# A change to a kernel

A Trainium2 kernel in raw Bass. Each change is traced through the code before it is run; then its result is given, and at the end why.

## The inputs

From the reference program:

~~~python
D_MODEL = 1024
BATCH = 1
SEQ = 512
DEPTH = 2
CTX_LEN = 256
GRID_W = 64
HA = 8
DH_A = 64
DV_A = 2 * DH_A
D_A = HA * DV_A
ROPE_BASE = 10000.0
Q_BLOCK = 128
F_GROUPS = 4
F_GROUP_W = 128
D_F = F_GROUPS * F_GROUP_W
HC = 8
HS_C = 64
D_C = HC * HS_C
LORA_W = 64
LORA_A = 64
LORA_G = 128
D_CS = 2 * D_C + 2 * LORA_W + 2 * LORA_A
D_CO = D_C + LORA_G
N_BRANCH = 3
D_FF = 2816
CONV_W = 3
LN_EPS = 1e-5
GN_EPS = HS_C * 1e-5
HEAD_NORM_EPS = 1e-5
IN_GROUPS = (('q', HA * 2 * DH_A), ('k', HA * 2 * DH_A), ('v', D_A), ('f', D_F),
             ('cs', D_CS), ('co', D_CO), ('gate', N_BRANCH * D_MODEL))
D_IN = 2 * HA * 2 * DH_A + D_A + D_F + D_CS + D_CO + N_BRANCH * D_MODEL
kernel_name = 'hybrid_diffattn_fnet_rwkv7_prefix_block'
_drawn_inputs = setup_inputs
def setup_inputs(seed: int = 0) -> dict:
    key = jax.random.key(seed)
    ks = iter(jax.random.split(key, 40))
    f32 = jnp.float32
    L, D = DEPTH, D_MODEL
    beta = (8.0 * DEPTH) ** -0.25
    def nrm(shape, scale):
        return scale * jax.random.normal(next(ks), shape, f32)
    def unif(shape, lo, hi):
        return jax.random.uniform(next(ks), shape, f32, lo, hi)
    return {
        'x': nrm((BATCH, SEQ, D), 1.0),
        'c': nrm((BATCH, D), 1.0),
        'ctx': nrm((BATCH, CTX_LEN, D), 1.0),
        'c_ctx': nrm((D,), 1.0),
        'ada_w': nrm((L, D, 6 * D), 0.5 * D ** -0.5),
        'ada_b': nrm((L, 6 * D), 0.01),
        'w_in': nrm((L, D, D_IN), D ** -0.5),
        'lam_qk': nrm((L, 4, DH_A), 0.1),
        'subln_g': 1.0 + nrm((L, DV_A), 0.02),
        'tshift_mu': unif((L, 2, D_CS + D_CO), 0.0, 0.5),
        'rw_w0': unif((L, 2, D_C), -5.0, 0.0),
        'rw_w2': nrm((L, 2, LORA_W, D_C), 0.5 * LORA_W ** -0.5),
        'rw_a0': nrm((L, 2, D_C), 0.5),
        'rw_a2': nrm((L, 2, LORA_A, D_C), 0.5 * LORA_A ** -0.5),
        'rw_g2': nrm((L, LORA_G, D_C), LORA_G ** -0.5),
        'rw_kk': 1.0 + nrm((L, D_C), 0.1),
        'rw_ka': 1.0 + nrm((L, D_C), 0.1),
        'rw_rk': nrm((L, HC, HS_C), 0.1),
        'rw_lnw': 1.0 + nrm((L, D_C), 0.02),
        'rw_lnb': nrm((L, D_C), 0.02),
        'w_pa': nrm((L, D_A, D), D_A ** -0.5),
        'w_pf': nrm((L, D_F, D), D_F ** -0.5),
        'w_pc': nrm((L, D_C, D), D_C ** -0.5),
        'w_o': nrm((L, D, D), beta * D ** -0.5),
        'ln1_g': 1.0 + nrm((L, D), 0.02),
        'ln1_b': nrm((L, D), 0.02),
        'ffn_up': nrm((L, D, 2 * D_FF), D ** -0.5),
        'ffn_conv': nrm((L, CONV_W, D_FF), CONV_W ** -0.5),
        'ffn_conv_b': nrm((L, D_FF), 0.02),
        'ffn_down': nrm((L, D_FF, D), beta * D_FF ** -0.5),
        'ln2_g': 1.0 + nrm((L, D), 0.02),
        'ln2_b': nrm((L, D), 0.02),
    }
def setup_inputs(seed=0):
    import zlib
    import numpy as np
    out = dict(_drawn_inputs(seed))
    spreads = {}
    factors = {'ctx': 3.386,
     'ada_b': 8.0,
     'lam_qk': 8.0,
     'subln_g': 43.045,
     'rw_w2': 8.0,
     'rw_a0': 6.398,
     'rw_a2': 7.756,
     'rw_kk': 8.0,
     'rw_ka': 6.442,
     'rw_rk': 3.454,
     'rw_lnw': 64.0,
     'rw_lnb': 52.939,
     'ffn_conv_b': 21.412}
    for name, (base, spread) in spreads.items():
        noise = np.random.default_rng([zlib.crc32(name.encode()), seed]).standard_normal(out[name].shape)
        drawn = base * np.exp(spread * noise) if base else spread * noise
        out[name] = __import__('jax').numpy.asarray(drawn.astype(out[name].dtype))
    for name, factor in factors.items():
        out[name] = (out[name] * factor).astype(out[name].dtype)
    return out
~~~

## The kernel

This version passes the check below. Parts that the changes do not touch are left out, as marked.

~~~python
import math
from contextlib import ExitStack, contextmanager
import numpy as np
import concourse.bass as bass
from concourse import mybir
F32 = mybir.dt.float32
I32 = mybir.dt.int32
F32R = mybir.dt.float32r
ALU = mybir.AluOpType
ACT = mybir.ActivationFunctionType
AX = mybir.AxisListType
P = 128
D_MODEL, SEQ, CTX_LEN, DEPTH, GRID_W = 1024, 512, 256, 2, 64
TOK = SEQ + CTX_LEN
# ... lines 15 to 22 left out
CTILES = D_C // P
# ... lines 24 to 35 left out
C = 64
GCOL = CTILES * P
# ... lines 38 to 43 left out
LEVELS = (1, 2, 4, 8, 16, 32)
(M_ID, M_LO, M_UP, M_LOI, M_UPI, M_LO1, M_UP1) = range(7)
def tables():
# ... lines 47 to 58 left out
    lv = [low(b) for b in LEVELS[1:]] + [low(b).T for b in LEVELS[1:]]
# ... lines 60 to 82 left out
    def sem(name):
        if name not in sems:
            sems[name] = nc.alloc_semaphore(nc.get_next_instruction_name() + "_" + name)
        return sems[name]
# ... lines 87 to 91 left out
def bc(ap, n, axis=1):
    v = ap.unsqueeze(axis)
    shape = list(v.shape)
    shape[axis] = n
    return v.to_broadcast(shape)
def program(nc, A, out):
    with ExitStack() as top:
        def sb(scope, name, shape, dt=F32):
            return scope.enter_context(nc.sbuf_tensor(nc.get_next_instruction_name() + "_" + name, shape, dt))
        ps = top.enter_context(nc.psum_tensor("ps", [P, 4096], F32))
        bank = lambda b, n=512, o=0: ps[:, b * 512 + o:b * 512 + o + n]
# ... lines 103 to 151 left out
        def ada_add(dve, sem, u, l, m, b):
# ... lines 153 to 156 left out
            dve.tensor_tensor(o, i, bc(bias, 2, 3), ALU.add).then_inc(sem("ada_add"), 1)
# ... lines 158 to 161 left out
        with ExitStack() as sc, stage(nc) as (block, sem):
            rows = [sb(sc, f"rows{i}", [P, P]) for i in range(2 * DEPTH)]
# ... lines 164 to 206 left out
            def _(pe):
                pe.wait_ge(sem("rows_in"), 16 * len(row_src))
                pe.wait_ge(sem("const_in"), 48)
                for i, src in enumerate(rows):
                    n = (PA, PB)[i % 2]["end"]
                    pe.transpose(bank(i, n), src[0:n, :], ident[0:n, 0:n]).then_inc(sem("columns"), 1)
# ... lines 213 to 220 left out
            def _(dve):
# ... lines 222 to 226 left out
                for i in range(2 * DEPTH):
                    dst, n = (pa, pb)[i % 2][i // 2], (PA, PB)[i % 2]["end"]
                    dve.wait_ge(sem("columns"), i + 1)
                    dve.tensor_copy(dst[:, :], bank(i, n)).then_inc(sem("dve"), 1)
# ... lines 231 to 255 left out
        def split_hi(act, sem, rings, n, kt=KT):
# ... lines 257 to 260 left out
            act.activation(rings[1][:, n % n_split, 0:kt, :], rings[0][:, n % n_raw, 0:kt, :], ACT.Copy).then_inc(sem("w_hi"), 1)
        def split_lo(eng, sem, rings, n, kt=KT):
# ... lines 263 to 343 left out
        def rwkv_inputs(l, h, rings, last):
# ... lines 345 to 349 left out
            with ExitStack() as s2, stage(nc) as (block, sem):
# ... lines 351 to 355 left out
                lo = sb(s2, "lora_out", [P, 2, 2, TOK])
# ... lines 357 to 364 left out
                side = ps[:, 2048:2048 + TOK]
# ... lines 366 to 374 left out
                def _(sp):
# ... lines 376 to 381 left out
                    def store_lora(m):
                        sp.wait_ge(sem("lora"), 2 * m + 2)
                        sp.dma_start(sg_d[:, m // 4, :, m % 4, :], lo[:, m % 2, :, :]).then_inc(sem(f"lo_out{m % 2}"), 16)
# ... lines 385 to 425 left out
                def _(pe):
                    def beside(p):
# ... lines 428 to 486 left out
                def _(act):
                    def beside(p):
# ... lines 489 to 498 left out
                        if SUMS.get(p) == CTILES - 1:
                            act.wait_ge(sem("kk_ss"), 1)
                            act.activation(inv[:, :], side[0:HC, :], ACT.Sqrt).then_inc(sem("norm"), 1)
# ... lines 502 to 530 left out
                def _(dve):
                    def normed(t):
                        dve.wait_ge(sem("spread"), t + 1)
                        dve.scalar_tensor_tensor(kk[:, t, :], kf[:, t, :], col("kk", t), side, ALU.mult, ALU.mult).then_inc(sem("kk_done"), 1)
# ... lines 535 to 563 left out
        def rwkv_scan(l, s2, h, rings, o_w, last):
            G = [P, GCOL]
            two = lambda name: [sb(s2, f"{name}{d}", G) for d in range(2)]
            masks = sb(s2, "masks", [P, 7, C])
            lvm = sb(s2, "lvmasks", [P, 10, C], I32)
            reset = sb(s2, "reset", [P, GCOL])
# ... lines 570 to 573 left out
            Kttm, NAT, T, TT, Y, MT = ([spare[:, (2 * i + d) * GCOL:(2 * i + d + 1) * GCOL] for d in range(2)] for i in range(6))
            MV, U, W2s = Y, T, NAT
            sg, Lr, EN, a, Bh, Bp = (two(n) for n in ("sg", "Lr", "EN", "a", "Bh", "Bp"))
# ... lines 577 to 582 left out
            kd, Kt, rk = kI, kkI, a
            raw = lambda s: rings[0][:, (s + o_w) % 3]
            hi, lo = (lambda s, i=i: rings[i][:, (s + o_w) % 2] for i in (1, 2))
# ... lines 586 to 601 left out
            pieces = [(s, w) for s, (_, _, widths) in enumerate(slots) for w in widths]
            ends = [sum(p <= s for p, _ in pieces) for s in range(len(slots))]
            parts = []
            for i, (s, w) in enumerate(pieces):
                parts += [(i, s, w, range(0, 4)), (i, s, w, range(4, 8))] if w == BOTH[0] else [(i, s, w, range(8))]
            points = ["prod0", "turn0", "prod1", "turn1"] + [f"{k}{n}" for n in range(5) for k in ("Y", "off", "offT")]
            points += ["W1", "W2", "U0", "S0", "U1", "S1", "end"]
            wanted = ["prod0", "prod1", "W1", "W2", "U0", "S0", "U1", "S1"] + [f"Y{n}" for n in range(5)] + [f"offT{n}" for n in range(5)]
# ... lines 610 to 612 left out
            span, first = {("first", 0): (0, n_first)}, n_first
            for g in range(N_G):
                for p in points:
                    n = wanted[:share[g]].count(p)
                    span[p, g] = (first, first + n)
                    first += n
            assert first == len(parts)
            slot_group = [min(g for g in range(N_G) if span["end", g][1] >= [n for n, q in enumerate(parts) if q[1] == s][-1] + 1)
                          for s in range(len(slots))]
            turned = [s for s, (j, _, _) in enumerate(slots) if J_Q <= j < N_PROJ]
            paired = lambda w: w.rearrange("p k (c a w r) -> p (k c) w a r", c=2, a=2, w=2)
# ... lines 624 to 629 stand in the diff
            side = lambda ap, n_lv, odd: ap.rearrange("p (n w b) -> p n w b", w=2, b=LEVELS[n_lv + 1])[:, :, odd, :]
            state_of = lambda g, q: S[(2 * g + q) % 3]
            with stage(nc) as (block, sem):
                @block.sync
                def _(sp):
                    def load(s):
                        c = slots[s][1]
                        if s >= 5:
                            sp.wait_ge(sem("w_lo"), s - 4)
                        sp.dma_start(raw(s), w_src[:, :, c:c + P]).then_inc(sem(f"w_in{s % 3}"), 16)
                    def inputs(g):
                        for d in range(2):
                            r = slice(at[g][d], at[g][d] + P)
# ... lines 643 to 667 left out
                    sp.dma_start(lvm[:, :, :], A["lvmasks"]).then_inc(sem("const"), 16)
                    inputs(0)
                    sp.dma_start(rope[:, :, :], A["rope"]).then_inc(sem("rope"), 16)
                    def put_rotated(s):
                        sp.wait_ge(sem("rot"), turned.index(s) + 1)
                        sp.dma_start(rot_d[slots[s][0] - J_Q], rs[turned.index(s) % 2][:, :]).then_inc(sem("rot_out"), 16)
                    g_now, n_in = 0, 0
                    for s, (j, _, widths) in enumerate(slots):
# ... lines 676 to 702 left out
                def _(pool):
                    def split(s):
                        pool.wait_ge(sem("w_hi"), s - 1)
                        if s in turned:
                            for v in range(2):
                                m = pool.tensor_tensor(halves(lo(s))[:, :, v], paired(raw(s))[:, :, v],
                                                       halves(hi(s))[:, :, v].bitcast(F32), ALU.subtract)
                            m.then_inc(sem("w_lo"), 1)
                        else:
                            pool.tensor_tensor(lo(s), raw(s), hi(s).bitcast(F32), ALU.subtract).then_inc(sem("w_lo"), 1)
                    def rotate(s):
                        n = turned.index(s)
# ... lines 715 to 731 left out
                def _(pe):
                    def fill(point, g):
                        for i, s, (c0, n_c), ks in parts[span[point, g][0]:span[point, g][1]]:
                            if ks[0] == 0:
                                if s >= 2:
                                    pe.wait_ge(sem("w_lo"), s - 1)
                                if i >= 2:
                                    pe.wait_ge(sem("result"), i - 1)
                                    if pieces[i - 2][0] in turned:
                                        pe.wait_ge(sem("shifted"), turned.index(pieces[i - 2][0]) + 1)
                            whi, wlo = hi(s), lo(s)
                            for k in ks:
                                for v, (w, hv) in enumerate(((whi, h[0]), (whi, h[1]), (wlo, h[0]))):
                                    m = pe.matmul(bank(6 + i % 2, n_c), w[:, k, :], hv[:, k, c0:c0 + n_c],
# ... lines 746 to 748 left out
                    fill("first", 0)
                    for g in range(N_G):
                        want_y, R = want[g], rI[g % 2]
                        for d in range(2):
                            pe.wait_ge(sem("fm"), before(n_fm, g, d) + n_fm[g])
                            if d:
                                pe.wait_ge(sem("tm"), 8 * g + 4)
                            elif g:
                                pe.wait_ge(sem("S"), 2 * g)
# ... lines 758 to 773 stand in the diff
                            if d:
                                pe.wait_ge(sem("prod"), before(n_pr, g, d))
                            if want_y:
                                product(4, 0, EN[d], R[d])
                            product(4, 256, Bh[d], Kt[d])
                            fill(f"prod{d}", g)
                            pe.wait_ge(sem(f"v{d}"), 16 * (g + 1))
                            pe.wait_ge(sem("prod"), before(n_pr, g, d) + n_pr[g])
                            for b, src in ((0, Kt[d]), (1, Bp[d]), (2, Lr[d]), (3, vI[d])):
                                for t in range(CTILES):
                                    m = pe.transpose(bank(b, P, t * P), src[:, t * P:(t + 1) * P], ident[:, :])
                                m.then_inc(sem("tmm"), 1)
                            fill(f"turn{d}", g)
                        def diag(b, stat, mov, name):
                            for hh, t in HT:
                                for i in range(2):
                                    c0 = hc(hh, t)
# ... lines 791 to 831 stand in the diff
                            for hh, t in HT:
                                for i in range(2):
                                    m = pe.matmul(ps[rows(i), d * 512 + hc(hh, t):d * 512 + hc(hh, t) + C],
                                                  MT[d][rows(i), hc(hh, t):hc(hh, t) + C],
                                                  Vtm[d][rows(i), tc(t, hh):tc(t, hh) + C], start=True, stop=True)
                            m.then_inc(sem("MVmm"), 1)
                        for d in range(2):
                            pe.wait_ge(sem(f"T{d}"), 6 * g + 6)
                        for d in range(2):
                            if d:
                                pe.wait_ge(sem("W1"), 2 * g + d)
                            for t in range(CTILES):
                                for i in range(2):
                                    for hh in range(2):
                                        m = pe.matmul(ps[rows(hh), (2 + i) * 512 + t * C:(2 + i) * 512 + (t + 1) * C],
                                                      Kttm[d][rows(i), tc(t, hh):tc(t, hh) + C],
                                                      TT[d][rows(i), hc(hh, t):hc(hh, t) + C], start=True, stop=True)
# ... lines 849 to 851 left out
                        for d in range(2):
                            pe.wait_ge(sem("MV"), 2 * g + d + 1)
                            diag(4 + d, TT[d], MV[d], "W2mm")
                        fill("W2", g)
                        for q in range(2):
# ... lines 857 to 863 left out
                            for t in range(CTILES):
                                for d in range(2):
                                    i = chunk_of(d, q)
                                    for hh in range(2):
                                        m = pe.matmul(ps[rows(i), hh * 512 + t * C:hh * 512 + (t + 1) * C],
                                                      W1T[d][rows(hh), tc(t, i):tc(t, i) + C],
                                                      S_q[rows(hh), (d * CTILES + t) * C:(d * CTILES + t + 1) * C], start=True, stop=True)
                            m.then_inc(sem("Umm"), 1)
                            state = lambda d, hh, t: ps[rows(hh), (2 + d) * 512 + t * C:(2 + d) * 512 + (t + 1) * C]
                            for t in range(CTILES):
                                for d in range(2):
                                    i = chunk_of(d, q)
                                    for hh in range(2):
                                        pe.matmul(state(d, hh, t), Ktm[d][rows(i), tc(t, hh):tc(t, hh) + C],
                                                  Vtm[d][rows(i), tc(t, hh):tc(t, hh) + C], start=t == 0, stop=False,
# ... lines 879 to 881 left out
                            for t in range(CTILES):
                                for d in range(2):
                                    i = chunk_of(d, q)
                                    for hh in range(2):
                                        m = pe.matmul(state(d, hh, t), Btm[d][rows(i), tc(t, hh):tc(t, hh) + C],
                                                      U[q][rows(i), hc(hh, t):hc(hh, t) + C], start=False, stop=True,
# ... lines 888 to 891 left out
                        if want_y:
                            for d in range(2):
                                for t in range(CTILES):
                                    for i in range(2):
                                        q = chunk_of(d, i)
                                        for hh in range(2):
                                            m = pe.matmul(ps[rows(hh), (4 + d) * 512 + tc(t, i):(4 + d) * 512 + tc(t, i) + C],
                                                          state_of(g, q)[rows(hh), (d * CTILES + t) * C:(d * CTILES + t + 1) * C],
# ... lines 900 to 902 left out
                            for d in range(2):
# ... lines 904 to 906 left out
                                for t in range(CTILES):
                                    for i in range(2):
                                        for hh in range(2):
                                            c0 = hc(hh, t)
                                            pe.matmul(out(i, hh, t), Vtm[d][rows(i), tc(t, hh):tc(t, hh) + C], QK[d][rows(i), c0:c0 + C],
                                                      start=t == 0, stop=False, skip_group_check=True)
                                for t in range(CTILES):
                                    for i in range(2):
                                        q = chunk_of(d, i)
                                        for hh in range(2):
                                            c0 = hc(hh, t)
                                            m = pe.matmul(out(i, hh, t), U[q][rows(i), c0:c0 + C], QB[d][rows(i), c0:c0 + C],
# ... lines 919 to 924 left out
                def _(act):
                    def copy_pieces(g, *points):
                        for p in points:
                            for i, s, (c0, n_c), ks in parts[span[p, g][0]:span[p, g][1]]:
                                if ks[-1] == KT - 1:
                                    if s >= 2:
                                        act.wait_ge(sem(f"stored{s % 2}"), 16 * (s // 2))
                                    if s - 2 in turned:
                                        act.wait_ge(sem("rot"), turned.index(s - 2) + 1)
                                    act.wait_ge(sem("piece"), i + 1)
                                    act.activation(res[:, s % 2, c0:c0 + n_c], bank(6 + i % 2, n_c), ACT.Copy,
                                                   scale=DH_A ** -0.5 if J_Q <= slots[s][0] < J_K else 1.0).then_inc(sem("result"), 1)
                                    if s in turned and c0 == 0:
                                        n = turned.index(s)
                                        if n >= 2:
                                            act.wait_ge(sem("rot_out"), 16 * (n - 1))
                                        for b in range(4):
                                            m = act.activation(rs[n % 2][32 * b:32 * b + 32, :], ps[32 * (b ^ 1):32 * (b ^ 1) + 32, (6 + i % 2) * 512:(7 + i % 2) * 512],
                                                               ACT.Copy, scale=DH_A ** -0.5 if slots[s][0] < J_K else 1.0)
                                        m.then_inc(sem("shifted"), 1)
                                    if i + 1 == ends[s] and s + 2 < len(slots):
# ... lines 946 to 948 left out
                                        if s + 2 in turned:
                                            for v in range(2):
                                                m = act.activation(halves(w_out)[:, :, v], paired(w_in)[:, :, v], ACT.Copy)
                                        else:
                                            m = act.activation(w_out, w_in, ACT.Copy)
# ... lines 954 to 970 left out
                    copy_pieces(0, "first")
                    for g in range(N_G):
                        for d in range(2):
                            for n_tm, (b, dst) in enumerate(((0, Kttm), (1, Btm), (2, Ktm), (3, Vtm))):
                                act.wait_ge(sem("tmm"), 8 * g + 4 * d + n_tm + 1)
                                act.activation(dst[d][:, :], bank(b), ACT.Copy).then_inc(sem("tm"), 1)
                            copy_pieces(g, f"prod{d}", f"turn{d}")
                        for n_lv in range(5):
                            for d in range(2):
# ... lines 980 to 986 stand in the diff
                        for d in range(2):
                            act.wait_ge(sem("MVmm"), 2 * g + d + 1)
                            act.activation(MV[d][:, :], bank(d), ACT.Copy).then_inc(sem("MV"), 1)
                        copy_pieces(g, "W1")
                        for d in range(2):
                            act.wait_ge(sem("W2mm"), 2 * g + d + 1)
                            for q in range(2):
                                r = rows(chunk_of(d, q))
                                act.activation(W2s[q][r, :], ps[r, (4 + d) * 512:(5 + d) * 512], ACT.Copy).then_inc(sem("W2"), 1)
# ... lines 996 to 998 left out
                        if want[g]:
                            for d in range(2):
# ... lines 1001 to 1003 left out
                                act.activation(yo[d][:, :], bank(4 + d), ACT.Copy).then_inc(sem("YR"), 1)
                        copy_pieces(g, "S1", "end")
                @block.vector
                def _(dve):
                    def sums(g, d):
                        n = 2 * g + d
                        rev = slice(None, None, -1) if d else slice(None)
# ... lines 1011 to 1023 left out
                        dve.scalar_tensor_tensor(g3(Bp[d][:, :]), g3(a[d][:, :]), -1.0, bc(pa[l][:, PA["ka"]:PA["ka"] + 4], P, 2),
# ... lines 1025 to 1030 left out
                    def scaled(g, d):
# ... lines 1032 to 1034 left out
                        dve.tensor_tensor(Kt[d][:, :], kkI[d][:, :], Lx[:, :], ALU.mult).then_inc(sem("fm"), 1)
                        dve.wait_ge(sem("exp"), 4 * n + 2)
                        dve.tensor_tensor(Bh[d][:, :], a[d][:, :], EN[d][:, :], ALU.mult).then_inc(sem("fm"), 1)
# ... lines 1038 to 1049 left out
                    dve.memset(reset[:, :], 1.0).then_inc(sem("one"), 1)
                    dve.wait_ge(sem("one"), 1)
                    dve.memset(g8(reset[:, :])[:, :, 0:1], 0.0).then_inc(sem("one"), 1)
                    dve.wait_ge(sem("one"), 2)
# ... lines 1054 to 1057 left out
                    for g in range(N_G):
                        want_y = want[g]
                        for d in range(2):
                            pv = lambda b, o: ps[:, b * 512:(b + 2) * 512].rearrange("p (h c) -> p h c", h=2)[:, :, o:o + 256]\
# ... lines 1062 to 1068 left out
                            dve.tensor_tensor(o4(NAT[d][:, :]), pv(0, 0), mk(strict), ALU.mult).then_inc(sem("prod"), 1)
                            dve.tensor_tensor(o4(T[d][:, :]), pv(0, 256), mk(lo1), ALU.mult).then_inc(sem("prod"), 1)
                            dve.wait_ge(sem("pmm"), n_p + (4 if want_y else 3))
                            dve.tensor_tensor(o4(MT[d][:, :]), pv(2, 0), mk(strict), ALU.mult).then_inc(sem("prod"), 1)
                            if want_y:
                                dve.tensor_tensor(o4(QB[d][:, :]), pv(2, 256), mk(incl), ALU.mult).then_inc(sem("prod"), 1)
                                dve.wait_ge(sem("pmm"), n_p + n_pr[g])
                                dve.tensor_tensor(o4(QK[d][:, :]), pv(4, 0), mk(incl), ALU.mult).then_inc(sem("prod"), 1)
                            dve.wait_ge(sem("pmm"), n_p + n_pr[g])
                            dve.tensor_tensor(o4(TT[d][:, :]), pv(4, 256), mk(up1), ALU.mult).then_inc(sem("prod"), 1)
                            m8 = lambda m: masks[:, m, :].unsqueeze(1).to_broadcast([P, 8, C])
                            dve.wait_ge(sem("prod"), n_p + n_pr[g])
                            dve.tensor_tensor(g8(T[d][:, :]), g8(T[d][:, :]), m8(M_ID), ALU.add)
                            dve.tensor_tensor(g8(TT[d][:, :]), g8(TT[d][:, :]), m8(M_ID), ALU.add).then_inc(sem(f"T{d}"), 1)
                        for n_lv in range(5):
                            for d in range(2):
                                lo, up = (n_lv, 5 + n_lv) if d == 0 else (5 + n_lv, n_lv)
                                b = LEVELS[n_lv + 1]
                                s8 = lambda ap, odd: ap.rearrange("p (g n w b) -> p g n w b", g=8, w=2, b=b)[:, :, :, odd, :]
# ... lines 1088 to 1096 stand in the diff
                                elif n_lv == 3:
                                    scaled(g + 1, 0)
                                elif n_lv == 4:
                                    sums(g + 1, 1)
                        for d in range(2):
                            dve.wait_ge(sem("W1mm"), 2 * g + d + 1)
                            dve.tensor_copy(W1T[d][:, :].rearrange("p (t i c) -> p i t c", t=CTILES, i=2),
                                            ps[:, 1024:2048].rearrange("p (i c) -> p i c", i=2)[:, :, 0:256]
                                            .rearrange("p i (t c) -> p i t c", t=CTILES)).then_inc(sem("W1"), 1)
                        half = lambda b: ps[:, b * 512:(b + 2) * 512].rearrange("p (b c) -> p b c", b=2)[:, :, 0:256]
                        for q in range(2):
# ... lines 1108 to 1118 left out
                            dve.tensor_tensor(S_n[:, :].rearrange("p (g v) -> p g v", v=C),
                                              S_q[:, :].rearrange("p (g v) -> p g v", v=C),
                                              bc(PC[:, g % 2, q].rearrange("p d t -> p (d t)"), C, 2), ALU.mult).then_inc(sem("SP"), 1)
# ... lines 1122 to 1138 left out
        def attention(l, oq, sm, ss, rings, last):
# ... lines 1140 to 1144 left out
            score = lambda n, c, w, o=0: ps[:, ((2 * n + c) % 3) * 1024 + o:((2 * n + c) % 3) * 1024 + o + w]
            aT_ps = lambda a, b: ps[:, 3072 + a:3072 + b]
            o_ps = bank(7, P, 384)
            n_keys = lambda u: TOK if u < LT else CTX_LEN
            k_tiles = lambda u: range(NT) if u < LT else range(LT, NT)
            with ExitStack() as sc, stage(nc) as (block, sem):
# ... lines 1151 to 1246 left out
                def _(act):
                    def v_copy(j):
                        act.wait_ge(sem("v_mm"), j + 1)
                        act.activation(vt[:, j % 2, :, :].rearrange("p t d -> p (t d)"), aT_ps(0, TOK), ACT.Copy).then_inc(sem("vt"), 1)
# ... lines 1251 to 1261 left out
                    for n, (j, u) in enumerate(units):
# ... lines 1263 to 1268 left out
                        act.activation(at[:, n % 2, 0:w], aT_ps(0, w), ACT.Copy).then_inc(sem("aT"), 1)
# ... lines 1270 to 1327 left out
        def merge_pa(l, oq, sm, ss, oc, y, rings, last):
# ... lines 1329 to 1336 left out
            with ExitStack() as sc, stage(nc) as (block, sem):
# ... lines 1338 to 1394 left out
                def _(pe):
# ... lines 1396 to 1399 left out
                    def beside(p):
# ... lines 1401 to 1445 left out
                def _(act):
                    def beside(p):
# ... lines 1448 to 1458 left out
                        if p in GATE:
# ... lines 1460 to 1463 left out
                            act.activation(gs[:, t % 2, 0:n_tok], pA, ACT.Copy).then_inc(sem("gs"), 1)
# ... lines 1465 to 1467 left out
                    def split(j):
# ... lines 1469 to 1472 left out
                        act.activation(whi(j)[:, 0:kt, :], rings[0][:, j % 3, 0:kt, :], ACT.Copy).then_inc(sem("w_hi"), 1)
                    act.wait_ge(sem("h_ms"), 1)
                    act.activation(rr[:, :], rr[:, :], ACT.Sqrt).then_inc(sem("h_std"), 1)
                    for k in range(HA):
                        act.wait_ge(sem("h_T"), k + 1)
                        act.activation(pair[0][:, k, 0:n_tok], pT(k), ACT.Copy, scale=subln[l][:, :]).then_inc(sem("o_hi"), 1)
# ... lines 1479 to 1489 left out
                def _(dve):
                    def beside(p):
# ... lines 1492 to 1518 left out
                    def even(k):
                        dve.tensor_tensor(head(k), head(k), bc(rr[:, k * nq:(k + 1) * nq], P, 2), ALU.mult).then_inc(sem("h_on"), 1)
# ... lines 1521 to 1571 left out
        def close(l, oc, y, rings, last):
# ... lines 1573 to 1582 left out
            FINAL = N - KT // 2
            KEPT = F_GROUPS * n_tok // (KT * P)
# ... lines 1585 to 1587 left out
            with ExitStack() as s2, stage(nc) as (block, sem):
# ... lines 1589 to 1592 left out
                hi, lo = (lambda n, i=i: kept_pair(n)[i - 1] if FINAL <= n < FINAL + KEPT else rings[i][:, (n + KT) % 2] for i in (1, 2))
# ... lines 1594 to 1608 left out
                yp = [sb(s2, f"y_{i}", [P, KT, n_tok], F32R) for i in ("lo", "hi")][::-1]
# ... lines 1610 to 1740 left out
                def _(act):
                    def split(n):
                        act.wait_ge(sem(f"w_in{n % 3}"), 16 * (n // 3 + (n % 3 == 2)))
                        act.wait_ge(sem("w_used"), pair_free(n))
                        act.activation(hi(n)[:, 0:kt_of(n), :], raw(n)[:, 0:kt_of(n), :], ACT.Copy).then_inc(sem("w_hi"), 1)
                    for k in range(CTILES):
                        act.activation(ocp[0][:, k, :], oc[:, k, 0:n_tok], ACT.Copy).then_inc(sem("oc_hi"), 1)
                    for n in range(N):
# ... lines 1749 to 1754 left out
                        for h in range(2):
                            kind, j, _ = dft_at.get((n, h), ("", 0, 0))
                            if kind == "of":
                                act.wait_ge(sem("ofmm"), j + 1)
                                act.activation(ofp[0][:, j, :], of_ps, ACT.Copy).then_inc(sem("of_hi"), 1)
                        if KT <= n < M:
                            act.wait_ge(sem("ysum"), n + 1)
                            act.activation(yp[0][:, n - KT, :], y[:, n - KT, 0:n_tok], ACT.Copy).then_inc(sem("y_hi"), 1)
# ... lines 1763 to 1780 left out
                def _(dve):
                    def transformed(step):
                        kind, j, i = step
                        if kind == "z":
# ... lines 1785 to 1788 left out
                            dve.tensor_copy(z[:, j % 2, 2 * i:2 * i + 2, :].rearrange("p a b -> p (a b)"), bank(4 + c % 2)).then_inc(sem("z"), 1)
# ... lines 1790 to 1863 left out
        def ffn(l, h, last):
# ... lines 1865 to 1885 left out
            FINAL = N - 2 * KL
# ... lines 1887 to 1911 left out
            with ExitStack() as s2, stage(nc) as (block, sem):
# ... lines 1913 to 1928 left out
                up = A["ffn_up"][l].rearrange("(k p) n -> p k n", p=P)
# ... lines 1930 to 1940 left out
                def _(sp):
                    for g, (kind, a, i) in enumerate(slots):
                        if g - 3 in by_dve:
                            sp.wait_ge(sem("w_lo_dve"), by_dve.index(g - 3) + 1)
                        elif g >= 3:
                            sp.wait_ge(sem("w_lo"), lo_count(g - 3))
                        if kind == "up":
                            o = (D_FF, 0)[i] + a * P
                            sp.dma_start(rings[0][:, g % 3, :, :], up[:, :, o:o + P]).then_inc(sem(f"w_in{g % 3}"), 16)
# ... lines 1950 to 1965 left out
                def _(pe):
# ... lines 1967 to 2013 left out
                    for t, n in final:
                        if n == 0:
                            released(first_user[FINAL] + t)
                        for kp in range(KL):
                            g = FINAL + n * KL + kp
                            if t == 0:
                                if g in by_dve:
                                    pe.wait_ge(sem("w_lo_dve"), by_dve.index(g) + 1)
# ... lines 2022 to 2031 left out
                def _(act):
                    def split(g):
# ... lines 2034 to 2036 left out
                        act.activation(pair(g)[0], rings[0][:, g % 3, :, :], ACT.Copy).then_inc(sem("w_hi"), 1)
                    split(1)
                    for g, (kind, j, i) in enumerate(slots):
                        if g + 2 < N:
                            split(g + 2)
                        if kind == "up" and i == 0:
# ... lines 2043 to 2045 left out
                            act.activation(cv[:, j % 2, 0:n_tok], p_of(g), ACT.Copy, scale=tap(1, j)).then_inc(sem("own"), 1)
# ... lines 2047 to 2049 left out
                        elif kind == "up":
                            act.wait_ge(sem("hf"), j + 1)
                            act.activation(hp[0][:, j % CH, :], cv[:, j % 2, 0:n_tok], ACT.Copy).then_inc(sem("hf_hi"), 1)
# ... lines 2053 to 2197 left out
~~~

## The check

Each version is built for the chip and then run in the instruction-level simulator with its race detector on. The run must end, and the outputs must be finite and agree with the reference within bounds. A version can fail by a data race, a semaphore race, a deadlock, NaN or inf, wrong values, a read of memory that it has not written, or a refusal by the build. The simulator fills memory that was never written with NaN and refuses most reads of bytes that still belong to an earlier tile.

## Change 1, to the kernel above

~~~diff
--- before.py
+++ after.py
@@ -624,6 +624,9 @@
             halves = lambda w: w.rearrange("p k (c w a r) -> p (k c) w a r", c=2, a=2, w=2)
             chunk_of = lambda d, q: q if d == 0 else 1 - q
             HT = [(hh, t) for t in range(CTILES) for hh in range(2)]
+            NEAR = [(1, t) for t in range(CTILES - 2, CTILES)]
+            FAR = [(hh, t) for hh in range(2) for t in range(CTILES) if (hh, t) not in NEAR]
+            row_of = lambda hh, t, i: i if (hh, t) in NEAR else 1 - i
             hc = lambda hh, t: (hh * CTILES + t) * C
             tc = lambda t, i: t * P + i * C
             rows = lambda i: slice(64 * i, 64 * i + 64)
@@ -758,16 +761,16 @@
                                 if want[g - 1]:
                                     pe.wait_ge(sem("YR"), y_before(g))
                                     pe.wait_ge(sem("Ysum"), y_before(g))
-                            def product(b, o, stat, mov, other=0):
+                            def product(b, o, stat, mov, turned_rows=False):
                                 for t in range(CTILES):
                                     for i in range(2):
                                         for hh in range(2):
-                                            m = pe.matmul(ps[rows(i ^ other), (b + hh) * 512 + o + t * C:(b + hh) * 512 + o + (t + 1) * C],
+                                            m = pe.matmul(ps[rows(row_of(hh, t, i) if turned_rows else i), (b + hh) * 512 + o + t * C:(b + hh) * 512 + o + (t + 1) * C],
                                                           stat[rows(hh), tc(t, i):tc(t, i) + C], mov[rows(hh), tc(t, i):tc(t, i) + C],
                                                           start=True, stop=True)
                                 m.then_inc(sem("pmm"), 1)
-                            product(0, 0, Bh[d], Kt[d], 1)
-                            product(0, 256, Kt[d], Bh[d], 1)
+                            product(0, 0, Bh[d], Kt[d], True)
+                            product(0, 256, Kt[d], Bh[d], True)
                             product(2, 0, EN[d], Kt[d])
                             if want_y:
                                 product(2, 256, Bh[d], R[d])
@@ -791,41 +794,59 @@
                                     m = pe.matmul(ps[rows(i), b * 512 + c0:b * 512 + c0 + C], stat[rows(i), c0:c0 + C],
                                                   mov[rows(i), c0:c0 + C], start=True, stop=True)
                             m.then_inc(sem(name), 1)
-                        def across(d, n_lv):
-                            for hh, t in HT:
-                                for i in range(2):
-                                    c0 = hc(hh, t)
-                                    m = pe.matmul(side(ps[rows(i), (4 + d) * 512 + c0:(4 + d) * 512 + c0 + C], n_lv, d),
-                                                  NAT[d][rows(1 - i), c0:c0 + C],
-                                                  side(T[d][rows(1 - i), c0:c0 + C], n_lv, d), start=True, stop=True)
-                            m.then_inc(sem(f"Ymm{d}"), 1)
-                        def flipped(d, n_lv, hh, t, i):
+                        def across_one(d, n_lv, hh, t, i):
+                            c0, r = hc(hh, t), rows(row_of(hh, t, i))
+                            at_c = (2 + d) * 512 + NEAR.index((hh, t)) * C if (hh, t) in NEAR else (4 + d) * 512 + c0
+                            return pe.matmul(side(ps[rows(i), at_c:at_c + C], n_lv, d), NAT[d][r, c0:c0 + C],
+                                             side(T[d][r, c0:c0 + C], n_lv, d), start=True, stop=True)
+                        def off_one(d, n_lv, hh, t, i):
+                            c0 = hc(hh, t)
+                            at_c = (2 + d) * 512 + 256 + NEAR.index((hh, t)) * C if (hh, t) in NEAR else d * 512 + c0
+                            return pe.matmul(side(ps[rows(row_of(hh, t, i)), at_c:at_c + C], n_lv, d), TT[d][rows(i), c0:c0 + C],
+                                             side(Y[d][rows(i), c0:c0 + C], n_lv, d), start=True, stop=True)
+                        def flipped_one(d, n_lv, hh, t, i):
                             c0 = hc(hh, t)
                             return pe.matmul(side(ps[rows(i), (2 + d) * 512 + c0:(2 + d) * 512 + c0 + C], n_lv, 1 - d),
                                              Y[d][rows(i), c0:c0 + C], side(TT[d][rows(i), c0:c0 + C], n_lv, 1 - d), start=True, stop=True)
+                        def across(d, n_lv):
+                            beside = [(across_one, n_lv, hh, t) for hh, t in NEAR]
+                            beside += [(flipped_one, n_lv - 1, 1, t) for t in range(CTILES)] if n_lv else []
+                            for n, (hh, t) in enumerate(FAR):
+                                for i in range(2):
+                                    m = across_one(d, n_lv, hh, t, i)
+                                    if n < len(beside):
+                                        one, lv, bh, bt = beside[n]
+                                        mT = one(d, lv, bh, bt, i)
+                            m.then_inc(sem(f"Ymm{d}"), 1)
+                            if n_lv:
+                                mT.then_inc(sem(f"offTb{d}"), 1)
                         def both_off(d, n_lv):
-                            for hh, t in HT:
+                            beside = [(off_one, hh, t) for hh, t in NEAR] + [(flipped_one, 0, t) for t in range(CTILES)]
+                            for n, (hh, t) in enumerate(FAR):
                                 for i in range(2):
-                                    c0 = hc(hh, t)
-                                    m = pe.matmul(side(ps[rows(1 - i), d * 512 + c0:d * 512 + c0 + C], n_lv, d), TT[d][rows(i), c0:c0 + C],
-                                                  side(Y[d][rows(i), c0:c0 + C], n_lv, d), start=True, stop=True)
-                                    mT = flipped(d, n_lv, hh, t, i)
+                                    m = off_one(d, n_lv, hh, t, i)
+                                    one, bh, bt = beside[n]
+                                    mT = one(d, n_lv, bh, bt, i)
                             m.then_inc(sem(f"off{d}"), 1)
                             mT.then_inc(sem(f"offT{d}"), 1)
                         pe.wait_ge(sem("tm"), 8 * g + 8)
                         for n_lv in range(5):
                             for d in range(2):
                                 pe.wait_ge(sem(f"T{d}"), 6 * g + n_lv + 1)
+                                if n_lv >= 2:
+                                    pe.wait_ge(sem(f"TTb{d}"), 4 * g + n_lv - 1)
                                 across(d, n_lv)
                             fill(f"Y{n_lv}", g)
                             for d in range(2):
                                 pe.wait_ge(sem(f"Y{d}"), 5 * g + n_lv + 1)
+                                if n_lv:
+                                    pe.wait_ge(sem(f"TTb{d}"), 4 * g + n_lv)
                                 if n_lv < 4:
                                     both_off(d, n_lv)
                                 else:
                                     for hh, t in HT:
                                         for i in range(2):
-                                            m = flipped(d, n_lv, hh, t, i)
+                                            m = flipped_one(d, n_lv, hh, t, i)
                                     m.then_inc(sem(f"offT{d}"), 1)
                                 fill((f"off{n_lv}", f"offT{n_lv}")[d], g)
                         for d in range(2):
@@ -980,7 +1001,10 @@
                                 act.wait_ge(sem(f"Ymm{d}"), 5 * g + n_lv + 1)
                                 if n_lv:
                                     act.wait_ge(sem(f"offT{d}"), 5 * g + n_lv)
-                                act.activation(side(Y[d][:, :], n_lv, d), side(bank(4 + d), n_lv, d), ACT.Copy).then_inc(sem(f"Y{d}"), 1)
+                                    act.wait_ge(sem(f"offTb{d}"), 4 * g + n_lv)
+                                n_far = len(FAR) * C
+                                act.activation(side(Y[d][:, 0:n_far], n_lv, d), side(bank(4 + d, n_far), n_lv, d), ACT.Copy)
+                                act.activation(side(Y[d][:, n_far:GCOL], n_lv, d), side(bank(2 + d, GCOL - n_far), n_lv, d), ACT.Copy).then_inc(sem(f"Y{d}"), 1)
                             copy_pieces(g, f"Y{n_lv}", f"off{n_lv}", f"offT{n_lv}")
                             if n_lv == 2 and g + 1 < N_G:
                                 decays(g + 1, 0)
@@ -1088,9 +1112,23 @@
                                 lm = lambda m, odd: bc(side(lvm[:, m, :], n_lv, odd), 8)
                                 if n_lv < 4:
                                     dve.wait_ge(sem(f"off{d}"), 4 * g + n_lv + 1)
-                                    dve.copy_predicated(s8(T[d][:, :], d), lm(lo, d), s8(bank(d), d))
+                                    dve.copy_predicated(s8(T[d][:, :], d)[:, 0:6], lm(lo, d)[:, 0:6], s8(bank(d), d)[:, 0:6])
+                                    dve.wait_ge(sem(f"offT{d}"), 5 * g + n_lv + 1)
+                                    dve.copy_predicated(s8(T[d][:, :], d)[:, 6:8], lm(lo, d)[:, 6:8], s8(bank(2 + d), d)[:, 4:6])
+                                first = slice(0, 4 if n_lv < 4 else 8)
                                 dve.wait_ge(sem(f"offT{d}"), 5 * g + n_lv + 1)
-                                dve.copy_predicated(s8(TT[d][:, :], 1 - d), lm(up, 1 - d), s8(bank(2 + d), 1 - d)).then_inc(sem(f"T{d}"), 1)
+                                dve.copy_predicated(s8(TT[d][:, :], 1 - d)[:, first], lm(up, 1 - d)[:, first],
+                                                    s8(bank(2 + d), 1 - d)[:, first]).then_inc(sem(f"T{d}"), 1)
+                            if n_lv < 4:
+                                for d in range(2):
+                                    up = 5 + n_lv if d == 0 else n_lv
+                                    b = LEVELS[n_lv + 1]
+                                    s8 = lambda ap, odd: ap.rearrange("p (g n w b) -> p g n w b", g=8, w=2, b=b)[:, :, :, odd, :]
+                                    lm = lambda m, odd: bc(side(lvm[:, m, :], n_lv, odd), 8)
+                                    dve.wait_ge(sem(f"offTb{d}"), 4 * g + n_lv + 1)
+                                    dve.wait_ge(sem(f"Y{d}"), 5 * g + n_lv + 2)
+                                    dve.copy_predicated(s8(TT[d][:, :], 1 - d)[:, 4:8], lm(up, 1 - d)[:, 4:8],
+                                                        s8(bank(2 + d), 1 - d)[:, 4:8]).then_inc(sem(f"TTb{d}"), 1)
                             if g + 1 < N_G:
                                 if n_lv == 2:
                                     sums(g + 1, 0)
~~~

### Trace

1. Hunks in order.
 - Names: `NEAR` = [(1,2),(1,3)], `FAR` = the six other (hh,t) pairs, and `row_of` (i for NEAR, 1-i for FAR).
 - PE products: the two that feed `NAT` and `T` now place NEAR blocks in rows(i).
 - PE levels: `across_one`, `off_one`, `flipped_one`; banks d, 2+d, 4+d; new semaphores `offTb{d}`, `TTb{d}`. The hh=1 part of a level's flipped product moves into the next level's `across`.
 - ACT: the copy to `Y` is split at column 384, and a wait on `offTb` is added.
 - DVE: the `T` update is split 6+2 and the `TT` update 4+4. The second `TT` part is a new loop that waits on `offTb` and `Y`, placed before `sums`/`scaled`.

2. Geometry. `hc` gives FAR the columns 0..383 and NEAR 384..511. The product writes bank b+hh from row tile hh, so the two row tiles still use different banks. For NEAR, `NAT` and `T` rows are rows(i); `across_one` reads r = rows(i) and writes rows(i). For FAR it reads rows(1-i) and writes rows(i), as before. `off_one` writes rows(row_of), the rows in which `T` holds that block. Data placement is consistent.

3. Can two row tiles write one bank and quadrant? Bank 4+d rows(i): FAR across only, from row tile 1-i. Bank d rows(1-i): FAR off only, from row tile i. Bank 2+d rows(i): NEAR across, NEAR off and flipped all read rows(i), so one row tile. The Trainium skill's PSUM page names a collision for different row tiles on one bank and quadrant; none arises here.

4. Are columns of bank 2+d overwritten early? Flipped hh=0 uses 0..255, flipped hh=1 256..511, NEAR across 0..127, NEAR off 256..383.
 - NEAR across at level n overwrites flipped hh=0 of level n-1. PE waits `T{d}` >= 6g+n+1, which DVE raises after reading those columns.
 - Flipped hh=1 of level n-1, in the same `across`, writes in the columns of NEAR off of level n-1, though in the other half of each `side` pair. DVE's `[:, 4:6]` read precedes that same `T` increment.
 - `both_off(n)` writes in the columns of NEAR across of level n and of flipped hh=1 of level n-1. PE waits `Y{d}` >= 5g+n+1 and `TTb{d}` >= 4g+n.
 Closed. All these matmuls use start=True and none accumulates, so cleared bits change no value.

5. Do ACT and DVE meet in bank 2+d? ACT's level-n read waits `Ymm{d}` and `offTb{d}` >= 4g+n. DVE's second `TT` part for level n-1 waits `Y{d}` >= 5g+n+1 (written as n_lv+2), so it follows ACT's read. DVE's first part for level n waits `offT{d}`, which follows `both_off(n)`, which waited on `Y`. Ordered.

6. Counts per group. `T`: 1+5 = 6. `off`: 4. `offT`: 4 in `both_off` and 1 at level 4, so 5. `offTb`: across at levels 1..4, so 4. `TTb`: levels 0..3, so 4. `Y`: only the second activation increments, so 5. For g=0, n_lv=1, ACT waits offTb >= 1, which the first `across` with n_lv=1 gives. For g=1, n_lv=4, it waits 8, the last of that group. Every threshold matches one increment.

7. Is `Y` overwritten while the deferred flipped product still reads it? ACT at level n waits `offTb` >= 4g+n, raised by the last of those matmuls. Closed by that line. The deferred matmul also reads `TT` hh=1, which DVE changes only after `offTb` >= 4g+n_lv+1.

8. Shapes: `side(bank(4+d, 384), ...)` with b=32 gives 6 pairs, and the 128-column part gives 2. On DVE, `[:, 6:8]` of `T` takes bank groups 4:6, which are columns 256..383, where NEAR off was put. Legal and matched.

9. Cross-engine order, level 0, g=0. DVE raises T0 and T1, then waits offTb0 >= 1 and Y0 >= 2. PE, after both `both_off` calls, runs `across(0,1)` on T0 >= 2, raising Ymm0 and offTb0. ACT has passed `copy_pieces` of level 0 and writes Y0. DVE goes on. Those `copy_pieces` waits concern PE pieces, stores and weight loads, and PE runs its fills before the next `across`, so no cycle shows. Level 1 has the same shape.

10. Level 2, g=0. DVE, after T0 and T1, enters the new loop and stops at `dve.wait_ge(sem(f"Y{d}"), 5 * g + n_lv + 2)`, that is Y0 >= 4. Y0 = 4 comes from ACT's level 3 copy. Before level 3, ACT runs
 `if n_lv == 2 and g + 1 < N_G: decays(g + 1, 0)`.
 DVE's matching call, `if n_lv == 2: sums(g + 1, 0)`, now stands after the new loop. Does `decays(1, 0)` need `sums(1, 0)`?

11. The body of `decays` is left out, so its place is fixed from printed lines. `scaled(g+1, 0)` runs on DVE at level 3 and waits `sem("exp")` >= 4n+2, with n counting (g, d). In the passing code that count must be reached before DVE finishes level 3. ACT's printed sequence from the level 2 copy on to `MVmm` holds only `Y` copies, `copy_pieces` and `decays(g+1, 0)`; `MVmm`, `W2mm` and later lines need the finished levels. So the exponentials of (g+1, 0) come from `decays(g+1, 0)`. Their results, `Lx` and `EN`, are the scaling factors of `Kt` and `Bh`. `sums` on DVE is the step scheduled just before; `reset`, ones with a zero at each chunk start, is a DVE-built mask of the kind a running sum per chunk takes. An exponential of a running sum has to wait for the sum, so `decays(1, 0)` waits for an increment inside `sums(1, 0)`. That wait is inferred from names and placement, not printed.

12. The resulting state. DVE sits at Y0 >= 4 ahead of `sums(1, 0)`. ACT sits in `decays(1, 0)`, waiting for `sums(1, 0)`, ahead of the level 3 copy that would make Y0 = 4. PE can finish `across(0,3)` and `across(1,3)` and then stops at Y0 >= 4. In the old order DVE's level 2 ended with `T` and went straight to `sums`, waiting for nothing ACT does at level 3. The added `Y` wait closes the cycle DVE -> ACT -> DVE. Could a schedule escape? Both queues are in program order and both waits are unconditional whenever g+1 < N_G. 768 tokens in groups of 128 give more than one group, so g=0 meets it.

13. At level 3, DVE waits Y0 >= 5 before `scaled(g+1, 0)`. ACT's printed lines between its level 3 and level 4 copies call no `decays`, so that one adds no cycle.

14. Weighing. Banks, rows, counts and data hazards all close. What remains is the wait on the next level's `Y` placed before `sums(g+1, 0)`, while ACT must pass `decays(g+1, 0)` before it can write that `Y`. This is met in the first group at level 2, on every schedule, before any output exists. The one unprinted link is the wait inside `decays`, which the schedule of `exp` and `scaled` makes very likely. The forecast is a deadlock.

Verdict before the run: it deadlocks (chance of passing: 10 in 100).

### Result

The version deadlocked.

~~~text
DeadlockException: Deadlock detected!
simulate(): machine quiescent with 12 timeline(s) still parked — deadlock:
  Core 0: ACT waits for DVE, DVE waits for ACT.
  Core 0: ACT is stuck at I-11680 (Activation, kernel.py:979): I-11568_sums (Sem167) is 6 and must be >= 9. DVE I-12826 (TensorScalarPtr, kernel.py:1040) would add 1, but comes 4 instructions after I-12819, where DVE is stuck; 29 more instructions would add to it.
  Core 0: DVE is stuck at I-12819 (CopyPredicated, kernel.py:1130): I-3192_Y0 (Sem145) is 3 and must be >= 4. ACT I-11692 (Activation, kernel.py:1007) would add 1, but comes 8 instructions after I-11680, where ACT is stuck; 26 more instructions would add to it.
  Core 0: SP is stuck at I-2072 (DMACopy, kernel.py:683): I-2011_result (Sem115) is 14 and must be >= 16. ACT I-11700 (Activation, kernel.py:956
~~~

## Trying a fix

Trace steps 10 to 12 found this cycle. DVE's `CopyPredicated` in the new loop has Y0 at 3 and needs 4, from ACT's level 3 copy. ACT, eight instructions ahead of that copy, needs `sums` 9 against 6, from DVE code behind the loop. Only the helper call's place is wrong.

~~~diff
--- before.py
+++ after.py
@@ -1120,4 +1120,11 @@
                                 dve.copy_predicated(s8(TT[d][:, :], 1 - d)[:, first], lm(up, 1 - d)[:, first],
                                                     s8(bank(2 + d), 1 - d)[:, first]).then_inc(sem(f"T{d}"), 1)
+                            if g + 1 < N_G:
+                                if n_lv == 2:
+                                    sums(g + 1, 0)
+                                elif n_lv == 3:
+                                    scaled(g + 1, 0)
+                                elif n_lv == 4:
+                                    sums(g + 1, 1)
                             if n_lv < 4:
                                 for d in range(2):
@@ -1130,11 +1137,4 @@
                                     dve.copy_predicated(s8(TT[d][:, :], 1 - d)[:, 4:8], lm(up, 1 - d)[:, 4:8],
                                                         s8(bank(2 + d), 1 - d)[:, 4:8]).then_inc(sem(f"TTb{d}"), 1)
-                            if g + 1 < N_G:
-                                if n_lv == 2:
-                                    sums(g + 1, 0)
-                                elif n_lv == 3:
-                                    scaled(g + 1, 0)
-                                elif n_lv == 4:
-                                    sums(g + 1, 1)
                         for d in range(2):
                             dve.wait_ge(sem("W1mm"), 2 * g + d + 1)
~~~

`sums(g + 1, 0)` again follows the level's `T` increments directly, so ACT can leave `decays` and write the level 3 `Y` before DVE needs it. The `Y` wait stays and keeps ACT and DVE apart in bank 2+d. All counts stay. `TTb` now comes after `sums` and `scaled`; a left-out wait there on a later PE step would close a new cycle, but the old placement makes that unlikely. A data race hidden by the deadlock remains the larger risk. Chance of passing: 86 in 100.

The patched version passed the check.

The pass confirms that the old place of the helper calls made the cycle; the patched version was not run on a chip. The patch cures the fault and keeps both waits of the second `TT` loop. It gives up the loop's place ahead of `sums` and `scaled`, so `TTb` and the PE level that waits for it follow that work. Moving ACT's `decays(g + 1, 0)` behind its level 3 `Y` copy would likely do too, as far as the left-out lines allow; it was not tried.

## Why change 1 failed

Two in-order queues hang when each places its wait ahead of the increment that the other needs; this follows from the code's order. Before the change DVE's level waited only for `off` and `offT` of that same level, so nothing of ACT's next level stood ahead of `sums`. A chip would hang too (not run): the Trainium skill's page on hangs names unsatisfiable semaphore waits as a cause.

The trace in hindsight. The forecast was right, and steps 10 to 12 decided it. Step 11 rested on left-out lines: the wait of `decays` on `sums` was inferred, and the message bears it out. Step 12's claim that PE stops at Y0 >= 4 is not settled, because `fill("Y3", 0)` stands between and the printed message breaks off before any PE entry. The bank, row and count closures of steps 2 to 8 fit the patched version, which keeps those lines and every threshold and only moves the helper calls ahead of the second `TT` loop. Step 13's level 3 count, Y0 >= 5, recounts as well, though `scaled` now comes before that wait.

To carry over. When a new cross-engine wait is placed ahead of existing increments, those inside a helper call included, check whether the engine that must satisfy that wait first needs one of them, directly or through another engine, level by level in each queue's program order.
